# A change to a kernel

A Trainium2 kernel in raw Bass. Each change is traced through the code before it is run; then its result is given, and at the end why.

## The inputs

From the reference program:

~~~python
D_MODEL = 1024
BATCH = 1
SEQ = 256
DEPTH = 2
PLE_DIM = 256
D_MIX = D_MODEL
CONV_WIDTH = D_MIX // 4
CONV_GROUPS = 4
CONV_KERNEL = 31
SSD_WIDTH = D_MIX // 2
SSD_HEADDIM = 64
SSD_HEADS = SSD_WIDTH // SSD_HEADDIM
SSD_NGROUPS = 2
SSD_STATE = 128
SSD_CONV = 4
SSD_CHUNK = 128
MLA_HEADS = 4
MLA_NOPE_DIM = 64
MLA_ROPE_DIM = 32
MLA_V_DIM = D_MIX // 4 // MLA_HEADS
MLA_WIDTH = MLA_HEADS * MLA_V_DIM
MLA_Q_RANK = D_MODEL // 4
MLA_KV_RANK = D_MODEL // 8
ROPE_BASE = 10000.0
Q_BLOCK = 128
D_FF = 7 * D_MODEL // 2
N_EXPERTS = 8
TOP_K = 2
MOE_BLOCK = 128
N_DENSE = (DEPTH + 1) // 2
N_MOE = DEPTH // 2
CONV_IN = 2 * CONV_WIDTH
SSD_XBC = SSD_WIDTH + 2 * SSD_NGROUPS * SSD_STATE
IN_COLS = CONV_IN + SSD_WIDTH + SSD_XBC + SSD_HEADS + MLA_Q_RANK + MLA_KV_RANK + MLA_ROPE_DIM
RMS_EPS = 1e-6
LN_EPS = 1e-5
kernel_name = 'hybrid_conv_ssd_mla_moe_ple_trunk'
~~~

The reference program's inputs, by name, type and shape:

~~~text
x: float32 [1, 256, 1024]
p: float32 [2, 1, 256, 256]
positions: int32 [1, 256]
attn_norm_g: float32 [2, 1024]
w_in: float32 [2, 1024, 2472]
conv_dw_w: float32 [2, 31, 256]
conv_dw_b: float32 [2, 256]
conv_ln_g: float32 [2, 256]
conv_ln_b: float32 [2, 256]
ssd_conv_w: float32 [2, 4, 1024]
ssd_conv_b: float32 [2, 1024]
ssd_dt_bias: float32 [2, 8]
ssd_a_log: float32 [2, 8]
ssd_d: float32 [2, 8]
ssd_norm_g: float32 [2, 512]
mla_q_norm_g: float32 [2, 256]
mla_w_uq: float32 [2, 256, 384]
mla_kv_norm_g: float32 [2, 128]
mla_w_ukv: float32 [2, 128, 512]
w_out: float32 [2, 1024, 1024]
ffn_norm_g: float32 [2, 1024]
dense_w_gate: float32 [1, 1024, 3584]
dense_w_up: float32 [1, 1024, 3584]
dense_w_down: float32 [1, 3584, 1024]
moe_router: float32 [1, 1024, 8]
moe_w_gate: float32 [1, 8, 1024, 3584]
moe_w_up: float32 [1, 8, 1024, 3584]
moe_w_down: float32 [1, 8, 3584, 1024]
ple_norm_g: float32 [2, 1024]
ple_w_gate: float32 [2, 1024, 1024]
ple_w_proj: float32 [2, 256, 1024]
final_norm_g: float32 [1024]
~~~

## The kernel

This version passes the check below. Parts that the changes do not touch are left out, as marked.

~~~python
from contextlib import ExitStack
import numpy as np
import concourse.bass as bass
from concourse import mybir
F32 = mybir.dt.float32
F32R = mybir.dt.float32r
I32 = mybir.dt.int32
U32 = mybir.dt.uint32
ALU = mybir.AluOpType
ACT = mybir.ActivationFunctionType
AX = mybir.AxisListType
P = 128
D = 1024
KT = D // P
SEQ = 256
NT = SEQ // P
DEPTH = 2
PLE = 256
CONVW = 256
CK = 31
SSDW = 512
SH = 8
SHD = SSDW // SH
SG = 2
SN = 128
SCONV = 4
XBC = SSDW + 2 * SG * SN
XT = XBC // P
MH = 4
NOPE = 64
ROPE = 32
HR = ROPE // 2
VD = 64
QD = NOPE + ROPE
QRANK = 256
KVRANK = 128
FF = 3584
FB = 512
NCB = FF // FB
FKT = FF // P
NE = 8
RMS_EPS = 1e-6
LN_EPS = 1e-5
C_CONV, C_Z, C_XBC = 0, 2 * CONVW, 2 * CONVW + SSDW
C_SM = C_XBC + XBC
SMW = SH + QRANK + KVRANK + ROPE
S_CQ, S_CKV, S_KR = SH, SH + QRANK, SH + QRANK + KVRANK
B_SIZE = NT * SMW + 2 * NT * SSDW + 2 * NT * MH * QD + NT * MH * VD + 2 * MH * SEQ + 3 * SEQ
RAW_IN = (6, 7, 8, 9)
SLOTS = 7
UNIT = 2048
HIGHS = 6
LEAD, MOE_LEAD = 3, 4
HALF_K = KT // 2
OUT_ORDER = (3, 1, 2, 0)
EXPERT_UNITS = 6 * NCB
DOWN_UNITS = 2 * NCB
assert EXPERT_UNITS % SLOTS == 0 and EXPERT_UNITS % HIGHS == 0
NEG = -1e30
LIGHT = P // 2
CHUNK = 1024
NCH = -(-FF // CHUNK)
PAIRS = NE // 2
PAIR_UNITS = 2 * EXPERT_UNITS
GROUP = 4
GROUP_DOWN = GROUP // 2
GROUP_ALL = GROUP + GROUP_DOWN
GROUP_ENDS = tuple(8 * ch + 4 * u + 3 for ch in range(NCH - 1) for u in range(2)) + (25, 27, EXPERT_UNITS - 1)
DOWN0 = EXPERT_UNITS - DOWN_UNITS
def layout(parts):
    at, out = 0, {}
    for name, n in parts:
        out[name] = at
        at += n
    return out, at
CONST_PARTS = [("ident", P), ("tri", P), ("ones", P), ("group", P), ("iota", P), ("mask", 2 * P), ("inv", HR)]
LAYER_PARTS = [("g_attn", KT), ("g_ffn", KT), ("g_ple", KT), ("cw", 2 * CK), ("cb", 2), ("lng", 2), ("lnb", 2),
               ("sw", XT * SCONV), ("sb", XT), ("dtb", SH), ("alog", SH), ("dskip", SH), ("sng", SSDW // P),
               ("qg", 2), ("kvg", 1)]
CONST_AT, CONST_N = layout(CONST_PARTS)
LAYER_AT, LAYER_N = layout(LAYER_PARTS)
def trunk(nc, params, x, p, positions, w_in, w_uq, w_ukv, w_out, dense_g, dense_u, dense_d, router,
          moe_g, moe_u, moe_d, ple_g, ple_p, final_g, out):
    with ExitStack() as ctx:
        def sb(name, n, dt=F32):
            return ctx.enter_context(nc.sbuf_tensor(name, [P, n], dt))
        def sem(name):
            return ctx.enter_context(nc.semaphore(name))
        def shared(name, n, over, n_over):
            at = -(-nc.sbuf_base // 32) * 32
            buf = sb(name, n)
            return buf, nc.alloc_sbuf_tensor_at(over, [P, n_over], F32R, offset=at)
        w_hi = sb("w_hi", HIGHS * UNIT, F32R)
        ring, ring_lo = shared("ring", SLOTS * UNIT, "ring_lo", SLOTS * UNIT)
        h_b = sb("h", NT * D)
        xs_b = sb("xs", NT * D)
        xT_b, xT_r = shared("xT", 2 * NT * D, "xT_parts", 2 * NT * D)
        arena_a, arena_a_r = shared("arena_a", FKT * SEQ, "hidden_a", FKT * SEQ)
        arena_b, arena_b_r = shared("arena_b", B_SIZE, "hidden_b", B_SIZE)
        par = sb("par", CONST_N + DEPTH * LAYER_N)
        small, small_r = shared("small", 2 * MH * QD + MH * (NOPE + VD), "hidden_c", 2 * MH * QD + MH * (NOPE + VD))
        wq_b, wkv_b = small[:, 0:2 * MH * QD], small[:, 2 * MH * QD:]
        rt = sb("rt", KT * NE)
        pos_i = sb("pos_i", NT, I32)
        trig = sb("trig", 5 * NT * HR)
        tiny = sb("tiny", 418)
        counted_r = sb("counted", 8 * NE, F32R)
        tri_r = sb("tri_parts", P + 1, F32R)
        tinyi = sb("tinyi", 2 * 8, U32)
        route = sb("route", 6 * NE)
        order = sb("order", 1 + 4 * PAIRS, I32)
        psum = ctx.enter_context(nc.psum_tensor("psum", [P, 8, 512], F32))
        h = h_b[:, :].rearrange("p (t d) -> p t d", t=NT)
        xs = xs_b[:, :].rearrange("p (t d) -> p t d", t=NT)
        xT_hi = xT_r[:, 0:NT * D].rearrange("p (k s) -> p k s", k=KT)
        xT_lo = xT_r[:, NT * D:].rearrange("p (k s) -> p k s", k=KT)
        def const(name, n=P):
            return par[:, CONST_AT[name]:CONST_AT[name] + n]
        def lp(L, name, i=0, n=1):
            a = CONST_N + L * LAYER_N + LAYER_AT[name] + i
            return par[:, a:a + n]
        ident, tri, ones, group, iota = (const(n) for n in ("ident", "tri", "ones", "group", "iota"))
        mask = const("mask", 2 * P)
        class View:
            def __init__(self, buf, at, end):
                self.buf, self.at, self.end = buf, at, end
            def __call__(self, n):
                a, self.at = self.at, self.at + n
                assert self.at <= self.end, (self.at, self.end)
                return self.buf[:, a:a + n]
        va = View(arena_a, 0, FKT * SEQ)
        cpad = va(2 * (CK - 1 + SEQ)).rearrange("p (m s) -> p m s", m=2)
        xpad_f = va(XT * (SCONV - 1 + SEQ))
        xpad = xpad_f.rearrange("p (m s) -> p m s", m=XT)
        xbcT = va(XT * SEQ).rearrange("p (m s) -> p m s", m=XT)
        z = va(NT * SSDW).rearrange("p (t c) -> p t c", t=NT)
        cacc = va(2 * SEQ).rearrange("p (m s) -> p m s", m=2)
        csq = va(2 * SEQ).rearrange("p (m s) -> p m s", m=2)
        ctmp = va(4 * NT * HR)
        z_f = z.rearrange("p t c -> p (t c)")
        hT_hi = arena_a_r[:, :].rearrange("p (k s) -> p k s", k=FKT)
        hT_lo = arena_b_r[:, 0:FKT * SEQ].rearrange("p (k s) -> p k s", k=FKT)
        ehT_hi = arena_a_r[:, 0:FKT * P].rearrange("p (k s) -> p k s", k=FKT)
        ehT_lo = arena_a_r[:, FKT * P:].rearrange("p (k s) -> p k s", k=FKT)
        dec = xpad_f[:, 0:NT * SH * P].rearrange("p (t h l) -> p t h l", t=NT, h=SH)
        vb = View(arena_b, 0, B_SIZE)
        sm_f = vb(NT * SMW)
        sm = sm_f.rearrange("p (t c) -> p t c", t=NT)
        xd = vb(NT * SSDW).rearrange("p (t c) -> p t c", t=NT)
        dx = vb(NT * SSDW).rearrange("p (t c) -> p t c", t=NT)
        st = sm_f[:, 0:SSDW]
        qk_f = vb(2 * NT * MH * QD)
        qf = qk_f[:, 0:NT * MH * QD].rearrange("p (t h d) -> p t h d", t=NT, h=MH)
        kf = qk_f[:, NT * MH * QD:].rearrange("p (t h d) -> p t h d", t=NT, h=MH)
        sc = [s.rearrange("p (h k) -> p h k", h=MH) for s in (qk_f[:, 0:MH * P], qk_f[:, MH * P:3 * MH * P])]
        vs = vb(NT * MH * VD).rearrange("p (t h d) -> p t h d", t=NT, h=MH)
        qkT_f = vb(2 * MH * SEQ)
        qT = qkT_f[:, 0:MH * SEQ].rearrange("p (h s) -> p h s", h=MH)
        kT = qkT_f[:, MH * SEQ:].rearrange("p (h s) -> p h s", h=MH)
        prT_f = qkT_f[:, 0:3 * MH * P]
        cqT = vb(2 * SEQ).rearrange("p (k s) -> p k s", k=2)
        ckvT = vb(SEQ)
        cbm = cqT.rearrange("p k s -> p (k s)").rearrange("p (t g l) -> p t g l", t=NT, g=SG)
        btok = ckvT.rearrange("p (g n) -> p g n", g=SG)
        prT = [prT_f[:, 0:MH * P].rearrange("p (h b q) -> p h b q", h=MH, b=1),
               prT_f[:, MH * P:].rearrange("p (h b q) -> p h b q", h=MH, b=2)]
        YW = SSDW + MH * VD
        ytok = xs_b[:, 0:NT * YW].rearrange("p (t c) -> p t c", t=NT)
        xdd = xs_b[:, NT * YW:NT * YW + SSDW]
        yT_hi, yT_lo = xT_hi, xT_lo
        xT_halves = (z_f[:, 0:D], xs_b[:, 0:D])
        xT = [xT_halves[kt // HALF_K][:, kt % HALF_K * SEQ:kt % HALF_K * SEQ + SEQ] for kt in range(KT)]
        squares = [xs_b[:, i * 512:i * 512 + 512] for i in range(3)]
        router_squares = [dx[:, 0, :], dx[:, 1, :], xd[:, 0, :]]
        diag = xs_b[:, 3 * 512:3 * 512 + NT * P].rearrange("p (t s) -> p t s", t=NT)
# ... lines 176 to 194 left out
        def elT(kt):
            ch, n = kt // 8, 4 if kt < 24 else 2
            at = 8 * ch + kt % 8 % n * 2 + kt % 8 // n
            return elT_f[:, at * LIGHT:at * LIGHT + LIGHT]
# ... lines 199 to 206 left out
        parked = nc.dram_tensor("parked", (P, 2 * NT * 512), F32).ap()
# ... lines 208 to 235 left out
        STEPS = 2 * NE
# ... lines 237 to 278 left out
            def __init__(self):
                self.full = [sem(f"full{b}") for b in range(8)]
                self.free = [sem(f"free{b}") for b in range(8)]
                self.count = [0] * 8
                self.uses = {}
            def fill(self, pe, name, b):
                if self.count[b]:
                    pe.wait_ge(self.free[b], self.count[b])
                self.count[b] += 1
                self.uses[name] = (b, self.count[b])
                return psum[:, b, :]
            def is_full(self, name):
                return self.full[self.uses[name][0]]
            def filled(self, eng, name):
                b, n = self.uses[name]
                eng.wait_ge(self.full[b], n)
                return psum[:, b, :]
            def is_free(self, name):
                return self.free[self.uses[name][0]]
            def taken(self, name):
                b, n = self.uses[name]
                return self.free[b], n
# ... lines 301 to 309 left out
        MOE_USED = EXPERT_UNITS - len(GROUP_ENDS)
        HT_FILLS = FKT // 4
        SCATTER = (4, 7, 7, 7)
        LAST_SCATTER = (4, 7, 0, 1)
        LIGHT_G, LIGHT_U = (1, 0, 1, 0), (3, 2, 3, 2)
        def position(c):
            if c < DOWN0:
                return c // GROUP * GROUP_ALL + c % GROUP
            j = c - DOWN0
            return j // GROUP_DOWN * GROUP_ALL + GROUP + j % GROUP_DOWN
        def unit_at(half, p):
            n, r = divmod(p, GROUP_ALL)
            if r < GROUP:
                return half, n * GROUP + r
            return 1 - half, DOWN0 + n * GROUP_DOWN + r - GROUP
        ROUND = [[unit_at(half, p) for p in range(EXPERT_UNITS)] for half in range(2)]
        assert all(position(c) == p for half in range(2) for p, (k, c) in enumerate(ROUND[half]))
        def is_start(i, c):
            return isinstance(i, int) and i == 0 and c < DOWN0
        def ch_done(i, ch):
            return i * NCH + ch + 1
        def hT_done(i, n):
            return i * HT_FILLS + n + 1
        def sc_done(i, n):
            return i * 4 + n + 1
        def xg_done(i, half):
            return i * 2 + half + 1
        def d_done(i, half):
            return i * 2 + half + 1
        def light_bank(i):
            return 5 if isinstance(i, int) and i == 0 else 1
        def step_done(i, k):
            return i * 2 + k + 1
        def turn_of(i, c):
            return i * EXPERT_UNITS + S0 + c
        def ring_of(half, p):
            return N0 - DOWN_UNITS + half * EXPERT_UNITS + p
        def ring_heavy(c, start=False):
            return N0 + c if start else ring_of(0 if c < DOWN0 else 1, position(c))
        def ring_light(c):
            return ring_of(1 if c < DOWN0 else 0, position(c))
        def light_round(i, c):
            return i if c < DOWN0 else i + 1
        def by_cols(w, c0, n=SEQ):
            return [(w.rearrange("(k p) n -> p k n", p=P)[:, :, c0:c0 + n], KT, n)]
        def by_rows(w, c0, n=512):
            v = w.rearrange("(k p) n -> p k n", p=P)
            return [(v[:, i * HALF_K:(i + 1) * HALF_K, c0:c0 + n], HALF_K, n) for i in range(2)]
        def whole_rows(w, i):
            return [(w.rearrange("(k p) n -> p k n", p=P)[:, 2 * i:2 * i + 2, :], 2, D)]
        def layer_front(L):
            wi, wo = w_in[L], w_out[L]
            return (sum((by_cols(wi, C_CONV + SEQ * i) for i in range(2)), []) + by_rows(wi, C_SM, SMW)
                    + sum((by_cols(wi, C_XBC + SEQ * i) for i in range(4)), []) + by_rows(wi, C_Z)
                    + sum((whole_rows(wo, i) for i in OUT_ORDER), []))
        def layer_ple(L):
            return whole_rows(ple_p[L], 0) + by_rows(ple_g[L], 0) + by_rows(ple_g[L], 512)
        def expert_unit(g, u, d, c):
            if c >= DOWN0:
                return whole_rows(d, c - DOWN0)[0]
            if c >= 24:
                return by_rows(g if c < 26 else u, (NCH - 1) * CHUNK)[c % 2]
# ... lines 372 to 374 left out
        def swiglu_unit(g, u, d, c):
            if c < 4 * NCB:
                return by_rows(g if c % 4 < 2 else u, (c // 4) * FB)[c % 2]
            return whole_rows(d, c - 4 * NCB)[0]
        FRONT = layer_front(0)
        NF = len(FRONT)
# ... lines 381 to 387 left out
        EXACT = [g in RAW_IN or g - FRONT1 in RAW_IN for g in range(N0)]
        TURN = [g - sum(EXACT[:g]) for g in range(N0)]
        PARTED = [g for g in range(N0) if not EXACT[g]]
        S0 = len(PARTED)
        def turn(g):
            return S0 + g - N0 if g >= N0 else TURN[g]
        def raw(g, n=UNIT):
            return ring[:, (g % SLOTS) * UNIT:(g % SLOTS) * UNIT + n]
        def high(g, n=UNIT):
            a = turn(g) % HIGHS * UNIT
            return w_hi[:, a:a + n]
        def heavy_high(c):
            a = (S0 + c) % HIGHS * UNIT
            return w_hi[:, a:a + UNIT]
        def low(g, n=UNIT):
            return ring_lo[:, (g % SLOTS) * UNIT:(g % SLOTS) * UNIT + n]
        def landed(g, i=0):
            return i * (16 * PAIR_UNITS // SLOTS) + 16 * (g // SLOTS + 1)
# ... lines 406 to 408 left out
        def _(pe):
# ... lines 410 to 427 left out
            def product(o, a, b, first, final):
                mm(o, a[0], b[0], start=first, stop=False)
                mm(o, a[0], b[1], start=False, stop=False)
                return mm(o, a[1], b[0], start=False, stop=final)
            def at(parts, *index):
                return tuple(x[index] for x in parts)
            ALLP = slice(None)
# ... lines 435 to 449 left out
            def wait_xT(kt):
                if kt // 2 in xT_banks:
                    pe.wait_ge(*xT_banks.pop(kt // 2))
# ... lines 453 to 491 left out
            def tokens_by_channels(keys, bs, n, between=None):
                for i in range(2):
                    half_product(keys, bs, n, i, None if i else between)
            def transpose_half(L, half):
                transpose_x(("n", 3 * L + 1), lambda t, half: banks.taken(("o", L, t, half)), 2, (2 * half, 2 * half + 1))
# ... lines 497 to 735 left out
            def embedding(L, w, half, t, b):
                o = banks.fill(pe, ("pp", L, half, t), b)
                for k in range(2):
                    last = product(o, at((pT_hi[L], pT_lo[L]), ALLP, k, slice(t * P, t * P + P)),
                                   at(w, ALLP, k, slice(half * 512, half * 512 + 512)), k == 0, k == 1)
                last.then_inc(banks.is_full(("pp", L, half, t)), 1)
# ... lines 742 to 857 left out
            def heavy_down(i, j):
                c = DOWN0 + j
                pe.wait_ge(lo_ready, turn_of(i, c) + 1)
                w = tuple(b.rearrange("p (k n) -> p k n", k=2) for b in (heavy_high(c), low(ring_heavy(c))))
# ... lines 862 to 873 left out
            def halves_of(b, x, w, n, first, final):
                for half in range(2):
                    last = mm(psum[half * LIGHT:half * LIGHT + LIGHT, b, 0:n], x, w[:, half * n:half * n + n],
                              start=first, stop=final)
                return last
# ... lines 879 to 896 left out
            def light_down(i, j, tail=False):
                g = ring_light(DOWN0 + j) if not tail else N0 - DOWN_UNITS + j
                pe.wait_ge(loaded[g % SLOTS], landed(g, i + 1))
                if j == 0 and tail:
# ... lines 901 to 934 left out
            def heavy_up(i):
                behind = not (isinstance(i, int) and i == 0)
                for k, c in ROUND[0]:
                    if k:
                        if behind:
                            light_down(i - 1, c - DOWN0)
                        continue
                    heavy_in(i, c)
# ... lines 943 to 951 left out
            def light_up(i, last=False):
                behind = not (isinstance(i, int) and i == 0)
                for k, c in ROUND[1]:
                    if k:
                        light_in(i, c)
                        if c in (25, 26) and not last:
                            if c == 25:
                                pe.wait_ge(lg_free, ch_done(i, 2))
                            else:
                                pe.wait_ge(lu_free, ch_done(i, 2))
                            for kt in range(4):
                                gather(i + 1, 0, kt + 4 * (c - 25))
                        continue
                    j = c - DOWN0
                    heavy_down(i, j)
                    if j == 0:
                        heavy_hidden(i, 6)
                    elif j == 1 and behind:
                        spread_gates(i - 1, 1)
                    elif j in (3, 7, 11, 13):
                        light_hidden(i, (3, 7, 11, 13).index(j))
                    elif j in (5, 9) and behind:
                        scatter_two(i - 1, 2 + (j - 5) // 4)
                    if j == 11:
                        spread_gates(i, 0)
# ... lines 977 to 1009 left out
            def after_unit(c, k):
                pe.wait_ge(lo_ready, turn_of(n_iter, c) + 1)
                return tuple(b.rearrange("p (k n) -> p k n", k=k) for b in (high(N0 + c), low(N0 + c)))
            def last_x(half):
                transpose_x(("n", 3 * DEPTH - 1), lambda t, half: (sc_free, sc_done(n_iter - 1, 2 * half + t)), 4,
                            (2 * half, 2 * half + 1))
# ... lines 1016 to 1037 left out
        def count_used(c):
            return sum(1 for n in range(c + 1) if n not in GROUP_ENDS)
# ... lines 1040 to 1053 left out
        def reader_at(r, half, p):
            first = isinstance(r, int) and r == 0
            if p < 0 and half:
                return heavy_reader(0, DOWN0 + p) if first else reader_at(r, 0, p + EXPERT_UNITS)
            if p < 0:
                return last_reader[N0 + p] if first else reader_at(r - 1, 1, p + EXPERT_UNITS)
# ... lines 1060 to 1065 left out
        def tail_back(n_iter, j, back):
            if j >= back:
                return light_reader(n_iter - 1, DOWN0 + j - back)
            return reader_at(n_iter, 0, j - back)
        def high_reader(i, c):
            if c >= HIGHS:
                return heavy_reader(i, c - HIGHS)
            if isinstance(i, int) and i == 0:
                return last_reader[PARTED[S0 + c - HIGHS]]
            return heavy_reader(i - 1, EXPERT_UNITS + c - HIGHS)
        @block.sync
        def _(sp):
            def load(g, src, k, n):
                sp.dma_start(raw(g, k * n).rearrange("p (k n) -> p k n", k=k), src).then_inc(loaded[g % SLOTS], 16)
# ... lines 1080 to 1087 left out
            def expert(at):
                which = order[0:1, at:at + 1] if isinstance(at, int) else order[0:1, bass.ds(at, 1)]
                ex = sp.value_load(which, min_val=0, max_val=NE - 1)
                return tuple(w[0, bass.ds(ex, 1)].rearrange("a k n -> (a k) n") for w in (moe_g, moe_u, moe_d))
            def beside(i, half, up, down):
                for p, (k, c) in enumerate(ROUND[half]):
                    sp.wait_ge(*reader_at(i, half, p - SLOTS))
                    load(ring_of(half, p), *expert_unit(*(up if c < DOWN0 else down), c))
            def pair(i):
                heavy, light_before = expert(i * 2 + 1), expert(i * 2)
                beside(i, 0, heavy, light_before)
                beside(i, 1, expert(i * 2 + 2), heavy)
            first = expert(1)
            for c in range(DOWN0):
                sp.wait_ge(*reader_at(0, 0, c - SLOTS))
                load(N0 + c, *expert_unit(*first, c))
# ... lines 1104 to 1112 left out
            for j in range(DOWN_UNITS):
                sp.wait_ge(*tail_back(n_iter, j, SLOTS))
                load(N0 - DOWN_UNITS + j, *expert_unit(*last, DOWN0 + j))
            for c, u in enumerate(after_moe):
                sp.wait_ge(*tail_back(n_iter, DOWN_UNITS + c, SLOTS))
# ... lines 1118 to 1153 left out
        def _(act):
            A = nc.scalar.activation
            def split(g):
                act.wait_ge(loaded[g % SLOTS], landed(g))
                if turn(g) >= HIGHS:
                    act.wait_ge(*last_reader[PARTED[turn(g) - HIGHS]])
                A(high(g, sizes[g]), raw(g, sizes[g]), ACT.Copy).then_inc(hi_ready, 1)
            def moe_split(i, c, g, landing):
                act.wait_ge(loaded[g % SLOTS], landing)
                act.wait_ge(*high_reader(i, c))
                A(heavy_high(c), raw(g), ACT.Copy).then_inc(hi_ready, 1)
            warmings = [0]
            def warm_up():
                warmings[0] += 1
                A(warm, const("ones", 1), ACT.Sqrt).then_inc(table_in, 1)
            def warmed():
                act.wait_ge(table_in, warmings[0])
# ... lines 1171 to 1177 left out
            def norm(k, quarters, squared=0):
                if k:
                    warm_up()
                for i in range(squared, 4):
                    square(k, i, quarters)
                roots(k, quarters)
# ... lines 1184 to 1199 left out
            def take_pT(L):
                o = banks.filled(act, ("pT", L))
                A(pT_hi[L], o.rearrange("p (k s) -> p k s", k=2), ACT.Copy).then_inc(p_hi_ready, 1)
            def park(half, t):
                o = banks.filled(act, ("pp", 1, half, t))
                a = (2 * half + t) * 512
                A(parking[:, a:a + 512], o, ACT.Copy).then_inc(banks.is_free(("pp", 1, half, t)), 1)
# ... lines 1207 to 1249 left out
                def silu_xbc(m0, m1):
                    for m in range(m0, m1):
                        if m % 2 == 0:
                            act.wait_ge(xtap_ready, 4 * L + m // 2 + 1)
                        A(xbcT[:, m, :], xbcT[:, m, :], ACT.Silu, bias=lp(L, "sb", m)).then_inc(xbc_ready, 1)
# ... lines 1255 to 1339 left out
            for L in range(DEPTH):
# ... lines 1341 to 1363 left out
                        last.then_inc(banks.is_free((("n", 3 * L + 1), 2 * half)), 1)
                if L == 0:
                    split(f + 2)
                else:
                    park(0, 0)
                roots(3 * L + 1, o_added)
                if L == 0:
                    act.wait_ge(rstd_ready, 1)
                    h_done = [(t, half, banks.taken(("d", t, half))) for t, half in quarters]
                    for c in range(EXPERT_UNITS):
                        cb = c // 4
                        if c < 4 * NCB and c % 4 == 1:
                            for t in range(NT):
                                o = banks.filled(act, ("g", cb, t))
                                if cb:
                                    act.wait_ge(*banks.taken(("u", cb - 1, t)))
                                A(dsg[:, t, :], o, ACT.Silu, scale=rstd[:, t:t + 1]).then_inc(banks.is_free(("g", cb, t)), 1)
                        if c < EXPERT_UNITS - 1:
                            split(f + c + LEAD)
                        if (4 < c < 4 * NCB and c % 4 == 1) or c == 4 * NCB:
                            for t in range(NT):
                                o = banks.filled(act, ("hT", cb - 1, t))
                                A(hT_hi[:, 4 * cb - 4:4 * cb, t * P:t * P + P],
                                  o.rearrange("p (k s) -> p k s", k=4), ACT.Copy).then_inc(h_hi_ready, 1)
                else:
                    act.wait_ge(rstd_ready, 2 * L + 1)
                    act.wait_ge(dv_ready, 1)
                    for t in range(NT):
                        last = A(ev[:, t:t + 1], dv[:, t:t + 1], ACT.Exp, scale=rstd[:, t:t + 1])
                    last.then_inc(ev_ready, 1)
                    park(0, 1)
                    park(1, 0)
                    park(1, 1)
                    act.wait_ge(flag_ready, 2)
                    before_last = act.value_load(order[0:1, 0:1], min_val=PAIRS - 2, max_val=2 * PAIRS - 2)
                    last_pair, n_iter = before_last + 1, before_last + 2
                    def take_heavy(i, half):
                        act.wait_ge(xg_full, xg_done(i, half))
                        A(xg_hi[:, 4 * half:4 * half + 4, :],
                          psum[:, (1, 3)[half], :].rearrange("p (k s) -> p k s", k=4), ACT.Copy).then_inc(moe_x_hi, 1)
                    def take_light(i):
                        act.wait_ge(lxg_full, i + 1)
                        A(xl_f, psum[:, light_bank(i), :], ACT.Copy).then_inc(lx_ready, 1)
                    def silu(i, ch):
                        act.wait_ge(g_full, ch_done(i, ch))
                        if ch:
                            act.wait_ge(u_free, ch_done(i, ch - 1))
                        n = CHUNK if ch < NCH - 1 else 512
                        A(sg_f[:, 0:n], psum[:, 0:n // 512, :].rearrange("p b c -> p (b c)"), ACT.Silu).then_inc(
                            g_free, 1)
                    def light_silu(i, ch):
                        act.wait_ge(lg_full, ch_done(i, ch))
                        if ch:
                            act.wait_ge(lu_free, ch_done(i, ch - 1))
                        n = 512 if ch < NCH - 1 else 256
                        A(light_s[:, 0:n], psum[:, LIGHT_G[ch], 0:n], ACT.Silu).then_inc(lg_free, 1)
                    def light_hi(i, ch):
                        act.wait_ge(lT_full, ch_done(i, ch))
                        n = 512 if ch < NCH - 1 else 256
                        A(elT_f[:, ch * 512:ch * 512 + n], psum[:, 4, 0:n], ACT.Copy).then_inc(lT_ready, 1)
                    def take_gates(i, k, b=7):
                        act.wait_ge(selgT_full, step_done(i, k))
                        A(selgT_f[k], psum[:, b, 0:NT * P], ACT.Copy).then_inc(selgT_ready, 1)
                    def heavy_hi(i, r):
                        act.wait_ge(hT_full, hT_done(i, r))
                        A(ehT_hi[:, 4 * r:4 * r + 4, :], psum[:, (4, 7)[r % 2], :].rearrange("p (k s) -> p k s", k=4),
                          ACT.Copy).then_inc(heavy_h_hi, 1)
                    def take_heavy_y(i):
                        for half in range(2):
                            act.wait_ge(d_full, d_done(i, half))
                            A(heavy_y[:, half * 512:half * 512 + 512], psum[:, 5 + half, :], ACT.Copy).then_inc(
                                ysb_ready, 1)
                    def take_light_y(i, b=5):
                        act.wait_ge(ld_full, i + 1)
                        A(light_y, psum[:, b, :], ACT.Copy).then_inc(ly_ready, 1)
                    take_heavy(0, 0)
                    act.wait_ge(loaded[N0 % SLOTS], landed(N0))
                    act.wait_ge(*last_reader[PARTED[turn(N0) - HIGHS]])
                    A(high(N0)[:, 0:CHUNK], raw(N0)[:, 0:CHUNK], ACT.Copy).then_inc(first_hi, 1)
                    A(high(N0)[:, CHUNK:], raw(N0)[:, CHUNK:], ACT.Copy).then_inc(hi_ready, 1)
                    split(N0 + 1)
                    take_heavy(0, 1)
                    take_light(0)
                    split(N0 + 2)
                    split(N0 + 3)
                    def split_at(i, half, p):
                        if p >= EXPERT_UNITS:
                            i, half, p = (i, 1, p - EXPERT_UNITS) if half == 0 else (i + 1, 0, p - EXPERT_UNITS)
                        k, c = ROUND[half][p]
                        if k == 0:
                            g = ring_of(half, p)
                            moe_split(i, c, g, landed(g, i))
                    def heavy_up(i):
                        start = isinstance(i, int) and i == 0
                        for p, (k, c) in enumerate(ROUND[0]):
                            if p == 0 and not start:
                                take_heavy_y(i - 1)
                                light_hi(i - 1, NCH - 1)
                            if k == 0:
                                if c == 26 and not start:
                                    take_light(i)
                                if c in (10, 18, 26):
                                    heavy_hi(i, 2 * (c // 8) - 2)
                                elif c in (11, 19, 27):
                                    heavy_hi(i, 2 * (c // 8) - 1)
                                if c in (3, 11, 19, 25):
                                    silu(i, c // 8)
                                if start and c + MOE_LEAD < DOWN0:
                                    g = ring_heavy(c + MOE_LEAD, True)
                                    moe_split(i, c + MOE_LEAD, g, landed(g))
                            if not start:
                                split_at(i, 0, p + MOE_LEAD)
                    def light_up(i, last=False):
                        behind = not (isinstance(i, int) and i == 0)
                        for p, (k, c) in enumerate(ROUND[1]):
                            before = ROUND[1][p - 1] if p else None
                            if p == 0 and behind:
                                take_light_y(i - 1)
                            if before == (0, DOWN0):
                                heavy_hi(i, 6)
                            elif before == (0, DOWN0 + 1) and behind:
                                take_gates(i - 1, 1)
                            elif before in ((0, DOWN0 + 3), (0, DOWN0 + 7), (0, DOWN0 + 11)):
                                light_hi(i, (before[1] - DOWN0) // 4)
                                if before[1] == DOWN0 + 11:
                                    take_gates(i, 0)
                            elif before in ((1, 3), (1, 11), (1, 19), (1, 25)):
                                light_silu(i, before[1] // 8)
                            if (k, c) == (1, 26) and not last:
                                take_heavy(i + 1, 0)
                            elif (k, c) == (1, 27) and not last:
                                take_heavy(i + 1, 1)
                            if not last or p + MOE_LEAD < EXPERT_UNITS:
                                split_at(i, 1, p + MOE_LEAD)
                    def last_downs(i):
                        take_heavy_y(i)
                        light_hi(i, NCH - 1)
                        for j in range(DOWN_UNITS):
                            if j == 9:
                                take_gates(i, 1, 5)
                            if j == DOWN_UNITS - MOE_LEAD:
                                after_split(i + 1, 0)
                        take_light_y(i, 2)
                    def after_split(n, c):
                        moe_split(n, c, N0 + c, landed(N0 + c, n))
                    heavy_up(0)
                    for i in range(PAIRS - 2):
                        light_up(i)
                        heavy_up(i + 1)
                    with act.Fori(PAIRS - 3, before_last) as before:
                        light_up(before + 1)
                        heavy_up(before + 2)
                    light_up(last_pair, last=True)
                    last_downs(last_pair)
                    h_done = [(t, half, (sc_free, sc_done(n_iter - 1, 2 * half + t))) for half in range(2) for t in range(NT)]
                if L:
                    for half in range(2):
                        after_split(n_iter, 1 + half)
                        take_xT(3 * L + 2, L, "g_ple", (2 * half, 2 * half + 1))
                else:
                    take_pT(L)
                    take_xT(3 * L + 2, L, "g_ple")
                    split(f + EXPERT_UNITS + 2)
                warm_up()
                for i in range(4):
                    square(3 * L + 2, i, h_done)
                roots(3 * L + 2, h_done)
                act.wait_ge(rstd_ready, 2 * L + 2)
                h_added = [(t, half, (h_ready, 4 * L + 2 * half + t + 1)) for half in range(2) for t in range(NT)]
                def first_half_squares():
                    for i in range(2):
                        square(3 * L + 3, i, h_added)
                def gates(half):
                    for t in range(NT):
                        if L == DEPTH - 1 and half and t:
                            square(3 * DEPTH, 2, h_added)
                        o = banks.filled(act, ("pg", L, half, t))
                        buf = sg if half == 0 else hs
                        A(buf[:, t, :], o, ACT.Sigmoid, scale=rstd[:, t:t + 1]).then_inc(banks.is_free(("pg", L, half, t)), 1)
                f = NF + EXPERT_UNITS
                if L == 0:
                    split(f + 3)
                    gates(0)
                    split(f + 4)
                    first_half_squares()
                    split(FRONT1)
                    gates(1)
                else:
                    after_split(n_iter, 3)
                    gates(0)
                    first_half_squares()
                    gates(1)
            norm(3 * DEPTH, h_added, squared=3)
        @block.vector
        def _(dve):
            V = nc.vector
            steps = [0]
            def step(ins):
                steps[0] += 1
                ins.then_inc(dve_step, 1)
                dve.wait_ge(dve_step, steps[0])
            def means_of(k, by_half=False):
                for t in range(NT):
                    i = t if by_half else 2 * t
                    dve.wait_ge(sumsq, 4 * k + i + 1)
                    V.tensor_scalar(ms[:, t:t + 1], ss[:, 2 * t:2 * t + 1], 1.0 / D, RMS_EPS, ALU.mult,
                                    ALU.add).then_inc(ms_ready, 1)
            def rstd_of(k):
                dve.wait_ge(rms_ready, NT * (k + 1))
                if k % 3:
                    V.reciprocal(rstd, rms).then_inc(rstd_ready, 1)
                    dve.wait_ge(rstd_ready, k - k // 3)
                else:
                    step(V.reciprocal(rstd, rms))
            def diagonals():
                for t in range(NT):
                    V.tensor_scalar(diag[:, t, :], ident, rstd[:, t:t + 1], None, ALU.mult).then_inc(xs_ready, 1)
            def f32(v):
                return v.bitcast(F32)
            def split(g):
                dve.wait_ge(hi_ready, turn(g) + 1)
                V.tensor_tensor(low(g, sizes[g]), raw(g, sizes[g]), f32(high(g, sizes[g])),
                                ALU.subtract).then_inc(lo_ready, 1)
            def moe_split(i, c, g):
                dve.wait_ge(hi_ready, turn_of(i, c) + 1)
                V.tensor_tensor(low(g), raw(g), f32(heavy_high(c)), ALU.subtract).then_inc(lo_ready, 1)
            def rest(lo, exact, hi, gain=None):
                if gain is None:
                    return V.tensor_tensor(lo, exact, f32(hi), ALU.subtract)
                return V.scalar_tensor_tensor(out=lo, in0=exact, scalar=gain, in1=f32(hi), op0=ALU.mult,
                                              op1=ALU.subtract)
# ... lines 1595 to 1602 left out
            def join_xT(L):
                dve.wait_ge(*banks.taken((("n", 3 * L), 3)))
                for half, o in enumerate(xT_halves):
                    kts = slice(half * HALF_K, half * HALF_K + HALF_K)
                    V.tensor_tensor(o.rearrange("p (k s) -> p k s", k=HALF_K), f32(xT_hi[:, kts, :]), f32(xT_lo[:, kts, :]),
                                    ALU.add).then_inc(exact_ready, 1)
            def bc(v, n):
                return v.unsqueeze(len(v.shape)).to_broadcast(list(v.shape) + [n])
            def heads(v, n=SH):
                return v.rearrange("p (h d) -> p h d", h=n)
# ... lines 1613 to 1883 left out
            def take_pT(L):
                dve.wait_ge(p_hi_ready, L + 1)
                o = banks.filled(dve, ("pT", L))
                rest(pT_lo[L], o.rearrange("p (k s) -> p k s", k=2), pT_hi[L]).then_inc(banks.is_free(("pT", L)), 1)
            def experts():
# ... lines 1889 to 1902 left out
                def pairs(v):
                    return v.rearrange("p (t e) -> p t e", t=NT)
                def each(v):
                    return v.unsqueeze(2).to_broadcast([P, NT, NE])
# ... lines 1907 to 1919 left out
                def across(v, n):
                    return v.unsqueeze(1).to_broadcast([P, n, NE])
                def sort(v0, n):
                    rows = slice(v0, v0 + n)
                    step(V.tensor_tensor(picked[:, rows], where.unsqueeze(1).to_broadcast([P, n, NE, NE]),
                                         table[:, rows].unsqueeze(2).to_broadcast([P, n, NE, NE]), ALU.mult))
                    step(V.tensor_reduce(ranked[:, rows], picked[:, rows], AX.X, ALU.add))
# ... lines 1927 to 1943 left out
                def by_step(t, b, buf):
                    return buf[:, t, b * NE:b * NE + NE].rearrange("p (i k) -> p i k", k=2)
# ... lines 1946 to 1949 left out
                def column(buf, t, i, k):
                    return buf[:, t, 2 * i + k:2 * i + k + 1] if isinstance(i, int) else buf[:, t, bass.ds(i * 2 + k, 1)]
                def build_sel(i, k):
                    n = LIGHT if k else P
                    for t in range(NT):
                        last = V.tensor_scalar(sel[:, t, 0:n], iota[:, 0:n], column(slot_of, t, i, k),
                                               rstd[:, t:t + 1], ALU.is_equal, ALU.mult)
                    last.then_inc(sel_ready, 1)
                def build_selg(i, k):
                    if k or not (isinstance(i, int) and i == 0):
                        dve.wait_ge(selgT_full, step_done(i, k) - 1)
                    for t in range(NT):
                        at, gate = column(slot_of, t, i, k), column(gate_of, t, i, k)
                        if k:
                            last = V.tensor_scalar(selg[:, t, :].rearrange("p (r s) -> p r s", r=2),
                                                   iota[:, 0:LIGHT].unsqueeze(1).to_broadcast([P, 2, LIGHT]),
                                                   at, gate, ALU.is_equal, ALU.mult)
                        else:
                            last = V.tensor_scalar(selg[:, t, :], iota, at, gate, ALU.is_equal, ALU.mult)
                    last.then_inc(selg_ready, 1)
                def take_heavy(i, half):
                    dve.wait_ge(moe_x_hi, xg_done(i, half))
                    kts = slice(4 * half, 4 * half + 4)
                    rest(xg_lo[:, kts, :], psum[:, (1, 3)[half], :].rearrange("p (k s) -> p k s", k=4),
                         xg_hi[:, kts, :]).then_inc(xg_free, 1)
                def gated(i, ch):
                    dve.wait_ge(g_free, ch_done(i, ch))
                    dve.wait_ge(u_full, ch_done(i, ch))
                    n = CHUNK if ch < NCH - 1 else 512
                    V.tensor_tensor(hs_f[:, 0:n], psum[:, 2:2 + n // 512, :].rearrange("p b c -> p (b c)"),
                                    sg_f[:, 0:n], ALU.mult).then_inc(u_free, 1)
                def light_gated(i, ch):
                    dve.wait_ge(lg_free, ch_done(i, ch))
                    dve.wait_ge(lu_full, ch_done(i, ch))
                    if ch:
                        dve.wait_ge(lT_full, ch_done(i, ch - 1))
                    n = 512 if ch < NCH - 1 else 256
                    V.tensor_tensor(light_h[:, 0:n], psum[:, LIGHT_U[ch], 0:n], light_s[:, 0:n], ALU.mult).then_inc(
                        lu_free, 1)
                def heavy_rest(i, r):
                    dve.wait_ge(heavy_h_hi, hT_done(i, r))
                    rest(ehT_lo[:, 4 * r:4 * r + 4, :], psum[:, (4, 7)[r % 2], :].rearrange("p (k s) -> p k s", k=4),
                         ehT_hi[:, 4 * r:4 * r + 4, :]).then_inc(hT_free, 1)
                def add_back(i, n, banks_of=SCATTER, nth=None):
                    t, half = divmod(n, 2)
                    dve.wait_ge(sc_full, sc_done(i, n if nth is None else nth))
                    v = h[:, t, half * 512:half * 512 + 512]
                    V.tensor_tensor(v, v, psum[:, banks_of[n], :], ALU.add).then_inc(sc_free, 1)
                build_sel(0, 0)
                sort(3, 1)
                step(V.scalar_tensor_tensor(out=mx, in0=ranked[:, 3, 0:1], scalar=float(LIGHT - P),
                                            in1=ranked[:, 3, PAIRS:PAIRS + 1], op0=ALU.add, op1=ALU.max))
                step(V.tensor_scalar(mx, mx, LIGHT + 0.5, float(PAIRS), ALU.is_gt, ALU.mult))
                V.tensor_scalar(order[:, 0:1], mx, float(PAIRS - 2), None, ALU.add).then_inc(flag_ready, 1)
                dve.wait_ge(ev_ready, 1)
                step(V.tensor_scalar(g1, ev, 1.0, None, ALU.add))
                step(V.reciprocal(g1, g1))
                step(V.tensor_tensor(g2, ev, g1, ALU.mult))
                V.tensor_tensor(pairs(o1), pairs(o1), each(g1), ALU.mult)
                step(V.tensor_tensor(pairs(o2), pairs(o2), each(g2), ALU.mult))
                step(V.tensor_tensor(table[:, 4:6, :], pairs(o1), pairs(o2), ALU.add))
                sort(4, 2)
                for t in range(NT):
                    rank = ranked[:, t, :].rearrange("p (k i) -> p i k", k=2)
                    for k in range(2):
                        V.tensor_scalar(by_step(t, 1, slot_of)[:, :, k], rank[:, :, k],
                                        -1.0 - (LIGHT if k else P), None, ALU.add)
                    gate = ranked[:, 2 * NT + t, :].rearrange("p (k i) -> p i k", k=2)
                    for b in range(2):
                        V.tensor_copy(by_step(t, b, gate_of), gate)
                dve.wait_ge(flag_ready, 2)
                before_last = dve.value_load(order[0:1, 0:1], min_val=PAIRS - 2, max_val=2 * PAIRS - 2)
                last_pair, n_iter = before_last + 1, before_last + 2
                take_heavy(0, 0)
                dve.wait_ge(xg_full, xg_done(0, 1))
                build_sel(0, 1)
                dve.wait_ge(first_hi, 1)
                V.tensor_tensor(low(N0)[:, 0:CHUNK], raw(N0)[:, 0:CHUNK], f32(high(N0)[:, 0:CHUNK]),
                                ALU.subtract).then_inc(first_lo, 1)
                dve.wait_ge(hi_ready, S0 + 1)
                V.tensor_tensor(low(N0)[:, CHUNK:], raw(N0)[:, CHUNK:], f32(high(N0)[:, CHUNK:]),
                                ALU.subtract).then_inc(lo_ready, 1)
                split(N0 + 1)
                take_heavy(0, 1)
                split(N0 + 2)
                split(N0 + 3)
                def split_at(i, half, p):
                    if p >= EXPERT_UNITS:
                        i, half, p = (i, 1, p - EXPERT_UNITS) if half == 0 else (i + 1, 0, p - EXPERT_UNITS)
                    k, c = ROUND[half][p]
                    if k == 0:
                        moe_split(i, c, ring_of(half, p))
                def heavy_up(i):
                    start = isinstance(i, int) and i == 0
                    for p, (k, c) in enumerate(ROUND[0]):
                        if k == 0:
                            if c == 8 and not start:
                                build_selg(i - 1, 1)
                            if c == 5 and not start:
                                build_sel(i, 1)
                            elif c in (7, 15, 23):
                                gated(i, c // 8)
                            elif c in (11, 19, 27):
                                if start and c == 19:
                                    dve.wait_ge(parked_out, 16)
                                heavy_rest(i, 2 * (c // 8) - 2)
                            elif c in (12, 20):
                                heavy_rest(i, 2 * (c // 8) - 1)
                            if c == 27:
                                gated(i, NCH - 1)
                            if not start and c in (14, 15):
                                add_back(i - 1, c - 14)
                            if start and c + MOE_LEAD < DOWN0:
                                moe_split(i, c + MOE_LEAD, ring_heavy(c + MOE_LEAD, True))
                            if c == 27:
                                heavy_rest(i, 5)
                        if not start:
                            split_at(i, 0, p + MOE_LEAD)
                def light_up(i, last=False):
                    behind = not (isinstance(i, int) and i == 0)
                    for p, (k, c) in enumerate(ROUND[1]):
                        before = ROUND[1][p - 1] if p else None
                        if before == (0, DOWN0):
                            heavy_rest(i, 6)
                        elif before == (0, DOWN0 + 5) and behind:
                            add_back(i - 1, 2)
                        elif before == (0, DOWN0 + 9) and behind:
                            add_back(i - 1, 3)
                        elif before in ((1, 7), (1, 15), (1, 23), (1, 27)):
                            light_gated(i, before[1] // 8)
                        if (k, c) == (1, 9):
                            build_selg(i, 0)
                        elif (k, c) == (1, 13) and not last:
                            build_sel(i + 1, 0)
                        elif (k, c) == (1, 27) and not last:
                            take_heavy(i + 1, 0)
                        elif (k, c) == (0, DOWN0 + DOWN_UNITS - 1) and not last:
                            take_heavy(i + 1, 1)
                        if not last or p + MOE_LEAD < EXPERT_UNITS:
                            split_at(i, 1, p + MOE_LEAD)
                def after_split(n, c):
                    moe_split(n, c, N0 + c)
                def last_downs(i):
                    build_selg(i, 1)
                    after_split(i + 1, 0)
                heavy_up(0)
                for i in range(PAIRS - 2):
                    light_up(i)
                    heavy_up(i + 1)
                with dve.Fori(PAIRS - 3, before_last) as before:
                    light_up(before + 1)
                    heavy_up(before + 2)
                light_up(last_pair, last=True)
                last_downs(last_pair)
                for nth, n in enumerate((0, 2, 1, 3)):
                    add_back(n_iter - 1, n, LAST_SCATTER, nth)
                return n_iter
            V.memset(eps_rms, RMS_EPS)
            V.memset(eps_ln, LN_EPS).then_inc(eps_ready, 1)
            n_iter = None
            for L in range(DEPTH):
                f = NF + L * FRONT1
                means_of(3 * L, L > 0)
                rstd_of(3 * L)
                if L == 0:
                    dve.wait_ge(params_in, 16)
                diagonals()
                split(f - NF)
                take_xT(3 * L, L, "g_attn")
                for g in range(1, 4):
                    split(f - NF + g)
                join_xT(L)
                mixers(L)
                take_columns(L, 1)
                if L == 0:
                    split(f + 2)
                means_of(3 * L + 1, by_half=True)
                rstd_of(3 * L + 1)
                if L == 0:
                    for c in range(EXPERT_UNITS):
                        cb = c // 4
                        if c < EXPERT_UNITS - 1:
                            split(f + c + LEAD)
                        if c < 4 * NCB and c % 4 == 3:
                            for t in range(NT):
                                dve.wait_ge(*banks.taken(("g", cb, t)))
                                o = banks.filled(dve, ("u", cb, t))
                                V.scalar_tensor_tensor(out=dhs[:, t, :], in0=o, scalar=rstd[:, t:t + 1],
                                                       in1=dsg[:, t, :], op0=ALU.mult, op1=ALU.mult).then_inc(
                                                           banks.is_free(("u", cb, t)), 1)
                        if (4 < c < 4 * NCB and c % 4 == 1) or c == 4 * NCB:
                            for t in range(NT):
                                dve.wait_ge(h_hi_ready, NT * (cb - 1) + t + 1)
                                o = banks.filled(dve, ("hT", cb - 1, t))
                                w = (slice(None), slice(4 * cb - 4, 4 * cb), slice(t * P, t * P + P))
                                rest(hT_lo[w], o.rearrange("p (k s) -> p k s", k=4), hT_hi[w]).then_inc(
                                    banks.is_free(("hT", cb - 1, t)), 1)
                    for t in range(NT):
                        for half in range(2):
                            o = banks.filled(dve, ("d", t, half))
                            v = h[:, t, half * 512:half * 512 + 512]
                            V.tensor_tensor(v, v, o, ALU.add).then_inc(banks.is_free(("d", t, half)), 1)
                else:
                    n_iter = experts()
                if L == 0:
                    take_pT(L)
                if L == 0:
                    take_xT(3 * L + 2, L, "g_ple")
                    split(f + EXPERT_UNITS + 2)
                else:
                    for half in range(2):
                        take_xT(3 * L + 2, L, "g_ple", (2 * half, 2 * half + 1))
                        moe_split(n_iter, 1 + half, N0 + 1 + half)
                means_of(3 * L + 2, by_half=L > 0)
                rstd_of(3 * L + 2)
                embed(L, n_iter)
            k = 3 * DEPTH
            means_of(k, by_half=True)
            rstd_of(k)
            dve.wait_ge(gfin_in, 16)
            for t in range(NT):
                for c in (slice(0, 512), slice(512, D)):
                    V.scalar_tensor_tensor(out=xs[:, t, c], in0=h[:, t, c], scalar=rstd[:, t:t + 1], in1=gfin[:, c],
                                           op0=ALU.mult, op1=ALU.mult).then_inc(out_ready, 1)
def _constants():
# ... lines 2175 to 2179 left out
    parts = [np.eye(P), i[:, None] <= i[None, :], np.ones((P, P)), group, np.tile(i, (P, 1)), mask,
             np.tile(inv, (P, 1))]
    return [a.astype(np.float32) for a in parts]
def _by_partition(a):
    a = np.asarray(a)
    return np.moveaxis(a.reshape(a.shape[:-1] + (-1, P)), -1, 0)
def _spread(a):
    return np.broadcast_to(np.asarray(a)[None], (P,) + np.asarray(a).shape)
def kernel(**inputs):
# ... lines 2189 to 2209 left out
    args = [nc.dram_tensor("in_" + n, a.shape, mybir.dt.from_np(a.dtype), kind="ExternalInput").ap()
            for n, a in arrays.items()]
    out = nc.dram_tensor("out", (1, SEQ, D), F32, kind="ExternalOutput").ap()
# ... lines 2213 to 2216 left out
~~~

## The check

Each version is built for the chip and then run in the instruction-level simulator with its race detector on. The run must end, and the outputs must be finite and agree with the reference within bounds. A version can fail by a data race, a semaphore race, a deadlock, NaN or inf, wrong values, a read of memory that it has not written, or a refusal by the build. The simulator fills memory that was never written with NaN and refuses most reads of bytes that still belong to an earlier tile.

## Change 1, to the kernel above

~~~diff
--- before.py
+++ after.py
@@ -62,7 +62,7 @@
 NCH = -(-FF // CHUNK)
 PAIRS = NE // 2
 PAIR_UNITS = 2 * EXPERT_UNITS
-GROUP = 4
+GROUP = 2
 GROUP_DOWN = GROUP // 2
 GROUP_ALL = GROUP + GROUP_DOWN
 GROUP_ENDS = tuple(8 * ch + 4 * u + 3 for ch in range(NCH - 1) for u in range(2)) + (25, 27, EXPERT_UNITS - 1)
@@ -1471,6 +1471,8 @@
                                 if start and c + MOE_LEAD < DOWN0:
                                     g = ring_heavy(c + MOE_LEAD, True)
                                     moe_split(i, c + MOE_LEAD, g, landed(g))
+                                elif start:
+                                    split_at(i, 1, c + MOE_LEAD - DOWN0)
                             if not start:
                                 split_at(i, 0, p + MOE_LEAD)
                     def light_up(i, last=False):
@@ -2061,6 +2063,8 @@
                                 add_back(i - 1, c - 14)
                             if start and c + MOE_LEAD < DOWN0:
                                 moe_split(i, c + MOE_LEAD, ring_heavy(c + MOE_LEAD, True))
+                            elif start:
+                                split_at(i, 1, c + MOE_LEAD - DOWN0)
                             if c == 27:
                                 heavy_rest(i, 5)
                         if not start:
~~~

### Trace

1. Hunks.
 - Hunk 1: `GROUP = 2`, so `GROUP_DOWN` = 1 and `GROUP_ALL` = 3. This alters `position`, `unit_at`, `ROUND`, and the ring slots from `ring_of(half, position(c))`.
 - Hunk 2 (ACT, `heavy_up`): for `start` and c = 24..27, `split_at(i, 1, c + MOE_LEAD - DOWN0)`, i.e. half 1, p = 0..3. It touches `loaded`, `w_hi` and `hi_ready`.
 - Hunk 3 (DVE): the same call. It touches `hi_ready`, the low ring and `lo_ready`.

2. The order. EXPERT_UNITS = 42, DOWN0 = 28. An up unit c sits at c//2*3 + c%2 and down j at 3j+2. The 28 ups fill 14 groups of two, so p runs 0..41 and the assertion on `ROUND` holds. Against the old order, odd downs stay (6n+5), even downs move from 6n+4 to 6n+2, and ups 4n+2 and 4n+3 move one later.

3. Is every heavy unit split once and in turn? `turn_of` counts in c order. In `heavy_up(0)`, steps c = 0..23 split units 4..27. Then p = 0, 1, 3 are light and p = 2 is (0, 28), so c = 26 splits unit 28. `light_up(0)` begins at p+4 = 4; its first heavy unit is p = 5, unit 29. Without the new branch p = 2 would be lost; with it there is no gap or double. Later rounds wrap through `if p >= EXPERT_UNITS`: step p = 40 gives (i, 1, 2), again unit 28. The last round stops at p+4 < 42.

4. Can the early split at c = 26 hang? Its g is `ring_of(1, 2)` = N0+30, whose slot held N0+23. Sync waits for `reader_at(0, 1, -5)`, which is `heavy_reader(0, 23)`. Unit 23 was split at c = 19, so PE reaches it without ACT's step 26. `high_reader(0, 28)` is unit 22, also earlier. DVE waits on `hi_ready` from that ACT copy; ACT's preceding `heavy_hi(0, 4)` needs nothing from DVE's step 26. No cycle shows.

5. Steady rounds, w_hi. Six heavy units back is nine positions in half 0. The split issued at step p is for p+4, so its reader is at p-5. The raw ring's seven slots make that load wait on p-3. Both are behind ACT. Across the boundary unit 28 needs unit 22 (position 33), while ACT is at 40.

6. Light hand-offs in half 1. Unit 7 is p = 10; DVE's `light_gated(i, 0)` runs at p = 11, where PE does down 3 and `light_hidden`. Units 15 and 23 meet downs 7 and 11 likewise. Unit 27 is p = 40, down 13 is p = 41: DVE runs `light_gated(i, 3)` first there, then `take_heavy(i + 1, 1)`. ACT's `light_silu(i, 3)` is at p = 38, after PE's unit 25 at 37. Gathers into banks 1 and 3 wait `lg_free` and `lu_free` for chunk 2, released at ACT p = 29 and DVE p = 35. These orders survive.

7. Does the earlier `heavy_down(i, 0)` lose an order? It uses banks 5 and 6 (`psum[:, 5 + half, :]`). For i > 0, ACT reads bank 5 in `take_light_y(i - 1)` at its p = 0. Formerly unit 28 was split in that same step, after the read, so `lo_ready` implied it. Now it is split at step 40 of half 0, before the read, while the write comes at p = 2. The printed wait `pe.wait_ge(lo_ready, turn_of(i, c) + 1)` no longer covers it. The Trainium skill's PSUM page makes TensorE writing a bank being read a collision. A wait on `ly_ready` may stand in the rest of `heavy_down`, which is left out.

8. The mirror case: `light_down(i - 1, 0)` writes bank 5 at p = 2 of half 0, after `take_heavy_y(i - 1)`. In the old order the preceding unit 3 was split before that read as well, so `lo_ready` never ordered this pair; the passing version needs its own ordering there, in lines left out. That suggests bank handovers are waited on explicitly, but does not prove step 7.

9. `heavy_hidden(i, 6)` also moves to p = 2. Its input comes from `gated(i, 3)` at DVE c = 27. For i > 0, DVE runs that before splitting unit 28 at position 40, so `lo_ready` covers it. For i = 0 the split at c = 26 precedes it, and the wait on `u_free` lies in left-out code. ACT's `heavy_hi(i, 6)` follows at p = 3.

10. The tail: `tail_back` goes through `reader_at(n_iter, 0, j - 7)` to positions 35..41 of the new ROUND. `GROUP_ENDS` is written in unit numbers and does not use GROUP, so its counts stand.

11. Weighing. The printed lines show a complete split order, live waits and no cycle. The riskiest access is the bank 5 write in `heavy_down(i, 0)` beside `take_light_y(i - 1)`; no printed line closes it, and a data race would be the failure if the hidden part has no wait. No fault is established by the printed lines, and the lost split is closed by `split_at(i, 1, c + MOE_LEAD - DOWN0)`. The forecast is a pass, with that race as the main alternative.

Verdict before the run: it passes the check (chance of passing: 64 in 100).

### Result

The version passed the check. It also gave the right result on a Trainium2 chip.

## Why change 1 passed

A near version deadlocked:

~~~text
DeadlockException: Deadlock detected!
simulate(): machine quiescent with 11 timeline(s) still parked — deadlock:
  Core 0: PE waits for DVE, DVE waits for ACT, ACT waits for PE.
  The program has branches, so an instruction said to be still to come may never run.
  Core 0: PE is stuck at I-3295 (EventSemaphore, just before kernel.py:429): lo_ready (Sem108) is 96 and must be >= 97. DVE I-12046 (TensorTensor, kernel.py:1589) would add 1, but DVE is stuck at it; 142 more instructions would add to it.
[cut]
~~~

From that version to this one:

~~~diff
--- before.py
+++ after.py
@@ -1472,4 +1472,6 @@
                                     g = ring_heavy(c + MOE_LEAD, True)
                                     moe_split(i, c + MOE_LEAD, g, landed(g))
+                                elif start:
+                                    split_at(i, 1, c + MOE_LEAD - DOWN0)
                             if not start:
                                 split_at(i, 0, p + MOE_LEAD)
@@ -2062,4 +2064,6 @@
                             if start and c + MOE_LEAD < DOWN0:
                                 moe_split(i, c + MOE_LEAD, ring_heavy(c + MOE_LEAD, True))
+                            elif start:
+                                split_at(i, 1, c + MOE_LEAD - DOWN0)
                             if c == 27:
                                 heavy_rest(i, 5)
~~~

With `GROUP = 2`, `ROUND[1][2]` becomes heavy unit 28 (`DOWN0`); with `GROUP = 4`, positions 0..3 of that half were all light. In the start round the printed splits stop at `c + MOE_LEAD < DOWN0`, so c = 0..23 split units 4..27, and `light_up(0)` begins at position 4. Only `split_at(i, 1, c + MOE_LEAD - DOWN0)`, at c = 26, covers position 2; c = 24, 25 and 27 fall on light units and do nothing. The call stands in both ACT and DVE, keeping unit order and counts matched.

The near version lacks both branches. Its first split after unit 27 is unit 29. PE's wait for `lo_ready` 97 likely is `heavy_down(0, 0)`, `turn_of(0, 28) + 1`, which implies S0 = 68. DVE I-12046 is then likely unit 29's subtraction, waiting for `hi_ready` 98, while 28 units plus unit 29 bring ACT's count to 97. ACT likely stops at `heavy_hi(0, 6)`, whose `hT_full` comes after PE's `heavy_down`. That is the cycle named. The deciding rule is in the code: each turn value needs every earlier unit split exactly once.

The trace in hindsight. Step 3 decided it: it found position 2 as unit 28, saw that without the branch it "would be lost", and checked later rounds through the wrap at step 40. The near version's deadlock confirms this. Steps 7, 8 and 9 rested on left-out lines of `heavy_down`, `light_down` and `heavy_hidden`. The pass settles for the simulator that bank 5 in step 7 and `heavy_hidden(0, 6)` in step 9 are ordered, though the ordering lines stay unseen; the chip run gave the right result but does not by itself prove that order. No chip run of the near version is shown.

To carry over. When an interleave of units changes in a pipeline whose splits run a fixed lead ahead, list the first positions of the next half that the special start round must prepare, and check that each engine still handles every unit once and in turn order.
